# A change to a kernel

A Trainium2 kernel in raw Bass. Each change is traced through the code before it is run; then its result is given, and at the end why.

## The inputs

From the reference program:

~~~python
D_MODEL = 1024
BATCH = 1
SEQ = 512
DEPTH = 1
N_Q_HEADS = 8
N_KV_HEADS = 2
Q_PER_KV = N_Q_HEADS // N_KV_HEADS
HEAD_DIM = D_MODEL // 16
WINDOW = 128
BLOCK = 128
BRANCH_WIDTH = D_MODEL // 2
KV_WIDTH = N_KV_HEADS * HEAD_DIM
LRU_BLOCKS = 8
LRU_BLOCK_DIM = BRANCH_WIDTH // LRU_BLOCKS
CONV_WIDTH = 4
CONV_PAD = (2, 1)
LRU_C = 8.0
SSM_GROUP = 16
SSM_GROUPS = BRANCH_WIDTH // SSM_GROUP
SSM_STATE = 64
N_BRANCH = 3
IN_COLS = BRANCH_WIDTH + 2 * KV_WIDTH + 3 * BRANCH_WIDTH + N_BRANCH * D_MODEL
N_GROUPS = 4
EXPERTS_PER_GROUP = 4
TOP_K = 2
D_EXPERT = D_MODEL // 4
NORM_EPS = 1e-6
MASK_VALUE = -1e30
kernel_name = 'hybrid_gated_swa_rglru_s5_hmoe'
~~~

The reference program's inputs, by name, type and shape:

~~~text
x: float32 [1, 512, 1024]
norm1_g: float32 [1, 1024]
w_in: float32 [1, 1024, 5376]
attn_sink: float32 [1, 8]
lru_conv_w: float32 [1, 4, 512]
lru_conv_b: float32 [1, 512]
lru_w_r: float32 [1, 2, 8, 64, 64]
lru_b_r: float32 [1, 2, 512]
lru_w_i: float32 [1, 2, 8, 64, 64]
lru_b_i: float32 [1, 2, 512]
lru_lambda: float32 [1, 2, 512]
ssm_a_re: float32 [1, 2, 32, 64]
ssm_a_im: float32 [1, 2, 32, 64]
ssm_log_step: float32 [1, 2, 32]
ssm_b_re: float32 [1, 2, 32, 64, 16]
ssm_b_im: float32 [1, 2, 32, 64, 16]
ssm_c_re: float32 [1, 32, 16, 64]
ssm_c_im: float32 [1, 32, 16, 64]
ssm_d: float32 [1, 512]
ssm_w_glu: float32 [1, 512, 1024]
ssm_b_glu: float32 [1, 1024]
w_branch: float32 [1, 3, 512, 1024]
w_out: float32 [1, 1024, 1024]
norm2_g: float32 [1, 1024]
moe_w_group: float32 [1, 1024, 4]
moe_b_group: float32 [1, 4]
moe_w_expert: float32 [1, 1024, 16]
moe_b_expert: float32 [1, 16]
moe_w1: float32 [1, 4, 4, 1024, 256]
moe_w3: float32 [1, 4, 4, 1024, 256]
moe_w2: float32 [1, 4, 4, 256, 1024]
final_norm_g: float32 [1024]
~~~

## The kernel

This version passes the check below. Parts that the changes do not touch are left out, as marked.

~~~python
import numpy as np
import concourse.bass as bass
from concourse import mybir
from contextlib import ExitStack
T, D = 512, 1024
P = 128
NT, KT = T // P, D // P
NQ, NKV, HD = 8, 2, 64
GQ = NQ // NKV
BW = D // 2
CT = BW // P
NBR = 3
COL_K, COL_V = BW, BW + NKV * HD
COL_XR = BW + 2 * NKV * HD
COL_GR, COL_U = COL_XR + BW, COL_XR + 2 * BW
COL_GATE = COL_XR + 3 * BW
CONV = 4
LB = 64
LRU_C = 8.0
G, C, N = 32, 16, 64
L = 8
NC = T // L
GP = G // 2
E, FE, NGRP = 16, 256, 4
SLAB = 2048
ROUND = E * P
MAXR = T // P
KC = 4
KC_K = KT // KC
EPS = 1e-6
NEG = -1e30
SCALE = HD ** -0.5
K_ID, K_DIST, K_TRI, K_ONE, K_E128, K_REV, K_DLT, K_END = 0, 128, 512, 640, 768, 784, 800, 816
R_G1, R_CW, R_CB, R_BR, R_BI, R_LAM, R_BG, R_END = 0, 8, 24, 28, 36, 44, 52, 60
def constants():
    c = np.zeros((P, K_END), np.float32)
    p = np.arange(P)
# ... lines 38 to 49 left out
    def __init__(self, size):
        self.size, self.jobs = size, []
    def add(self, key, by):
        self.jobs.append((key, by))
    def index(self, key):
        return next(n for n, (k, _) in enumerate(self.jobs) if k == key)
    def emptied(self, n):
        by = self.jobs[n][1]
        return by, sum(1 for _, b in self.jobs[:n + 1] if b == by)
def key_blocks(nb):
    lo, hi = max(0, nb - 1), min(NT - 1, nb + 1)
    return lo, hi - lo + 1
SSM_STEPS = {
# ... lines 63 to 67 left out
C_POWERS = {(0, 0): 0, (0, 2): 1, (0, 6): 2, (2, 1): 3}
def gates_order():
    order = [("u", n) for n in range(CT)] + [("xr", n) for n in range(CT)] + ["k", "v"]
    order += [("gr", n) for n in range(CT)] + [("q", n) for n in range(CT)]
    return order + [("g", b, d) for b in (1, 0, 2) for d in range(KT)]
def plan():
# ... lines 74 to 90 left out
    for ct in range(CT):
        for j in range(2):
            big.add(("gr" if ct < 2 else "q", 2 * (ct % 2) + j), "a")
        for g4 in range(4):
            tp.add(("w", ct, g4), "a")
        for h in range(2):
            sc.add(("st", 2 * ct + h), "v")
        for i in range(GQ if ct == CT - 1 else 0):
            sc.add(("s", 0, i), "v")
        for w in range(2):
# ... lines 101 to 103 left out
    for d in range(KT):
        for i in range(GQ if d + 1 < KT else 0):
            sc.add(("s", d + 1, i), "v")
        for k in range(key_blocks(d // 2)[1]):
# ... lines 108 to 112 left out
    for b in (0, 2):
        for d in range(KT):
            big.add(("g", b, d), "a")
            if b == 0:
                big.add(("p", 0, d), "v")
            for step, ct in SSM_STEPS.get((b, d), []):
                if step == "K":
                    sc.add(("kf", ct), "v")
                    sc.add(("kb", ct), "v")
                if step == "Y1":
                    for h in range(2):
                        big.add(("y1", ct, h), "a")
                if step == "Y2":
                    tp.add(("y2", ct, 0), "v")
                    tp.add(("y2", ct, 1), "v")
                if step == "Y3":
                    tp.add(("y3", ct), "a")
    for n in range(CT):
# ... lines 131 to 143 left out
def hybrid_block(nc, x, norm1_g, w_in, attn_sink, conv_w, conv_b, w_r, b_r, w_i, b_i, lam,
                 a_re, a_im, log_step, b_re, b_im, c_re, c_im, d_skip, w_glu, b_glu, w_branch,
                 w_out, norm2_g, w_group, b_group, w_expert, b_expert, w1, w3, w2, final_g,
                 consts, token_ids, out, probe=None):
    f32, i32, f32r = mybir.dt.float32, mybir.dt.int32, mybir.dt.float32r
    ALU, ACT, AX = mybir.AluOpType, mybir.ActivationFunctionType, mybir.AxisListType
    MUL, ADD, SUB, MAX = ALU.mult, ALU.add, ALU.subtract, ALU.max
    BIG, TP, SC = plan()
    ORDER = gates_order()
    POOL_SPLITS = 12
    ctx = ExitStack()
    with ctx:
        def sb(name, shape, dt=f32):
            return ctx.enter_context(nc.sbuf_tensor(name, shape, dt))
        def sem(name):
            return ctx.enter_context(nc.semaphore(name))
        def bc(ap, axis, n):
            a = ap.unsqueeze(axis)
            shape = list(a.shape)
            shape[axis] = n
            return a.broadcast_to(shape)
        NSLOT = MAXR * ROUND
        slot_table = nc.dram_tensor("slot_table", [NSLOT + 2 * P, 2], i32, kind="Internal").ap()
        hn2_rows = nc.dram_tensor("hn2_rows", [T, D], f32, kind="Internal").ap()
        pair_rows = nc.dram_tensor("pair_rows", [2 * T, D], f32, kind="Internal").ap()
        HS = SLAB // 2
        WR, WP, WL = 2, 2, 8
        cst = sb("cst", [P, K_END])
        tok = sb("tok", [P, 2, NT, 2], i32)
        prm = sb("prm", [P, R_END])
        with ExitStack() as early:
            hnh = early.enter_context(nc.sbuf_tensor("hnh", [P, KT, T], f32r))
            hnl = early.enter_context(nc.sbuf_tensor("hnl", [P, KT, T], f32r))
            wplain = early.enter_context(nc.sbuf_tensor("wplain", [P, WP, HS], f32))
            wraw = early.enter_context(nc.sbuf_tensor("wraw", [P, WR, HS], f32))
            wh = early.enter_context(nc.sbuf_tensor("wh", [P, 2, HS], f32r))
            wl = early.enter_context(nc.sbuf_tensor("wl", [P, 2, HS], f32r))
        xres = sb("xres", [P, NT, D])
        h2 = sb("h2", [P, NT, D])
        with ExitStack() as experts:
            w13h = experts.enter_context(nc.sbuf_tensor("w13h", [P, 2, KT, FE], f32r))
            w13l = experts.enter_context(nc.sbuf_tensor("w13l", [P, 2, KT, FE], f32r))
            xgTh = experts.enter_context(nc.sbuf_tensor("xgTh", [P, 2, KT, P], f32r))
            xgTl = experts.enter_context(nc.sbuf_tensor("xgTl", [P, 2, KT, P], f32r))
        wlate = sb("wlate", [P, WL, HS])
        mix = sb("mix", [P, NT * D])
        act = sb("act", [P, 2 * CT * T])
        late = sb("late", [P, 2176])
        xrp = sb("xrp", [P, CT * (T + CONV - 1)])
        xc = sb("xc", [P, CT * T])
        r1 = sb("r1", [P, 6 * SLAB])
        X = sb("X", [P, 4 * GP * (NC + 1)])
        U = sb("U", [P, G * NC])
        bb = sb("bb", [P, 4, GP, C])
        cc = sb("cc", [P, 2, GP, C])
        pw = sb("pw", [P, 2, L + 1, 2 * GP])
        aa = sb("aa", [P, 2, 4, GP])
        sm = sb("sm", [P, 96])
        lt = sb("lt", [P, 4, 8])
        dskip = sb("dskip", [2 * C, GP])
        dd = sb("dd", [2 * C, GP, C])
        slot_i = sb("slot_i", [P, 2, NT], i32)
        idx = sb("idx", [P, 4, 2], i32)
        ntot = sb("ntot", [1, 1], i32)
        ident = cst[:, K_ID:K_ID + P]
        xt = r1[:, 0:4096].rearrange("p (t d) -> p t d", t=NT)
        xs = r1[:, 4096:8192].rearrange("p (t d) -> p t d", t=NT)
        mixed = mix[:, :].rearrange("p (k t) -> p k t", k=KT)
        oatt, olru = [act[:, i * 2048:(i + 1) * 2048].rearrange("p (c t) -> p c t", c=CT) for i in range(2)]
        ossm = U[:, :].rearrange("p (c t) -> p c t", c=CT)
        branch_in = (oatt, olru, ossm)
        uT = olru
# ... lines 216 to 255 left out
        bge = X[:, 2208:2228]
        blank = X[:, 2240:2368].bitcast(i32).rearrange("p (n c) -> p n c", c=2)
        h2T = late[:, 0:2048].rearrange("p (b k s) -> p b k s", b=2, k=KT)
        pair = (h2, mix[:, :].rearrange("p (t d) -> p t d", t=NT))
# ... lines 260 to 275 left out
        banks = {"big": [ctx.enter_context(nc.psum_tensor(f"big{i}", [P, 512], f32)) for i in range(4)],
                 "tp": [ctx.enter_context(nc.psum_tensor(f"tp{i}", [P, 512], f32)) for i in range(2)],
                 "sc": [ctx.enter_context(nc.psum_tensor(f"sc{i}", [P, 512], f32)) for i in range(2)]}
# ... lines 279 to 283 left out
        raw_in, plain_in, last_in = ([sem(f"{name}_in{i}") for i in range(n)]
                                     for name, n in (("raw", WR), ("plain", WP), ("last", WL)))
        x_hi = sem("x_hi")
        hi_ready, lo_pool, lo_dve = sem("hi_ready"), sem("lo_pool"), sem("lo_dve")
# ... lines 288 to 304 left out
        w13_hi, w13_lo, w13_used, idx_in, xg_in = sem("w13_hi"), sem("w13_lo"), sem("w13_used"), sem("idx_in"), [sem("xg_in0"), sem("xg_in1")]
        xg_turned, rows_hi, rows_lo, hid_full, silu_done, hh_ready = sem("xg_turned"), sem("rows_hi"), sem("rows_lo"), sem("hid_full"), sem("silu_done"), sem("hh_ready")
        hT_full, hT_ready, y_full, yb_a, yb_v = sem("hT_full"), sem("hT_ready"), sem("y_full"), sem("yb_a"), sem("yb_v")
        rows_out = [sem("rows_out0"), sem("rows_out1")]
# ... lines 309 to 313 left out
        def in_slab(key, col):
            raw_slabs.append((key, [(lambda w: w.rearrange("p (k c) -> p k c", k=KT), w_in_v[:, :, col:col + P])]))
        def q_slab(i):
            raw_slabs.append((("q", i), [
                (lambda w, h=h: w.rearrange("p (k h c) -> p k h c", k=KT, h=2)[:, :, h, :],
                 w_in_v[:, :, (h * GQ + i) * HD:(h * GQ + i + 1) * HD]) for h in range(2)]))
        def branch_slab(slabs, b, n):
            cols = slice(n * 256, n * 256 + 256)
            if b:
                parts = [(lambda w: w.rearrange("p (k c) -> p k c", k=CT),
                          w_branch[b].rearrange("(k p) c -> p k c", p=P)[:, :, cols])]
            else:
                parts = [(lambda w, h=h: w[h * HD:(h + 1) * HD].rearrange("p (k c) -> p k c", k=CT),
                          w_branch[0, h * GQ * HD:(h + 1) * GQ * HD].rearrange("(k p) c -> p k c", p=HD)[:, :, cols])
                         for h in range(2)]
            slabs.append((("p", b, n), parts))
# ... lines 330 to 349 left out
        def slab_count(slabs, n, slots):
            return 16 * sum(len(slabs[m][1]) for m in range(n % slots, n + 1, slots))
        def index_of(slabs, key):
            return next(n for n, (k, _) in enumerate(slabs) if k == key)
        def lo_done(m):
            return (lo_pool, m + 1) if m < POOL_SPLITS else (lo_dve, m - POOL_SPLITS + 1)
        def split_lo(eng, tensor_tensor, m):
            eng.wait_ge(hi_ready, m + 1)
            tensor_tensor(wl[:, m % 2, :], wraw[:, m % WR, :], wh[:, m % 2, :].bitcast(f32), SUB).then_inc(lo_done(m)[0], 1)
        def pe_bank(eng, ring, key):
            r = rings[ring]
            n = r.index(key)
            if n >= r.size:
                by, count = r.emptied(n - r.size)
                eng.wait_ge(free[ring, by], count)
            return banks[ring][n % r.size]
        def full_bank(eng, ring, key):
            r = rings[ring]
            n = r.index(key)
            eng.wait_ge(full[ring], n + 1)
            return banks[ring][n % r.size]
        def emptied(ring, key):
            by, count = rings[ring].emptied(rings[ring].index(key))
            return free[ring, by], count
        def slab_last_job(key):
            if key[0] == "p":
                return BIG.index(("p", key[1], 2 * key[2] + 1))
            if key[0] == "wo":
                return BIG.index(("wo", NT - 1, key[1]))
            if key[0] == "z":
                return BIG.index(("z0", key[1]))
            return BIG.index(key)
        block = ctx.enter_context(nc.Block())
        @block.sync
        def _(sp):
            for t in range(NT):
                sp.dma_start(xt[:, t, :], x[t * P:(t + 1) * P, :]).then_inc(x_in, 16)
            def load_slab(slabs, n, slots, ring, done):
                for shape, src in slabs[n][1]:
                    sp.dma_start(shape(ring[:, n % slots, :]), src).then_inc(done[n % slots], 16)
            def load_plain(n):
                if n >= WP:
                    sp.wait_ge(full["big"], slab_last_job(plain_slabs[n - WP][0]) + 1)
                load_slab(plain_slabs, n, WP, wplain, plain_in)
# ... lines 394 to 411 left out
            def expert_w13(e, h):
                for j, w in enumerate((w1, w3)):
                    src = w[bass.ds(e, 1)].rearrange("o (k p) f -> p (o k) f", p=P)
                    sp.dma_start(w13[h][:, j], src).then_inc(ew_in[3 * h + j], 16)
            def expert_w2(e, h):
                src = w2[bass.ds(e, 1)].rearrange("o (k p) f -> p (o k) f", p=P)
                sp.dma_start(w2s[h], src).then_inc(ew_in[3 * h + 2], 16)
# ... lines 419 to 422 left out
            for t in range(NT):
                sp.wait_ge(h2_ready, t + 1)
                sp.dma_start(hn2_rows[t * P:(t + 1) * P, :], h2[:, t, :]).then_inc(h2_out, 16)
            sp.wait_ge(w13_lo, KC)
            expert_w13(2, 0)
            sp.wait_ge(n_ready, 1)
            rest = sp.value_load(ntot[0:1, 0:1], min_val=E - 4, max_val=MAXR * E - 4)
            with sp.Fori(2, rest + 2, 2) as g:
                for h in range(2):
                    sp.wait_ge(w13_lo, (g + h) * KC)
                    expert_w13((g + (h + 1)) % E, 1 - h)
                    sp.wait_ge(y_full, g + (h - 1))
                    expert_w2((g + h) % E, h)
            sp.wait_ge(w13_lo, (rest + 2) * KC)
            expert_w13(E - 1, 1)
            sp.wait_ge(y_full, rest + 1)
            expert_w2(E - 2, 0)
            sp.wait_ge(y_full, rest + 2)
            expert_w2(E - 1, 1)
            sp.wait_ge(rows_out[0], rest * 8 + 32)
            sp.wait_ge(rows_out[1], rest * 8 + 32)
            sp.wait_ge(n_ready, 1)
            pairs = pair_rows.rearrange("(t p c) d -> t p c d", p=P, c=2)
# ... lines 446 to 453 left out
        def _(pool):
            steps = [0]
            def link(ins):
                steps[0] += 1
                ins.then_inc(pool_step, 1)
                pool.wait_ge(pool_step, steps[0])
# ... lines 460 to 462 left out
            for m in range(POOL_SPLITS):
                split_lo(pool, nc.gpsimd.tensor_tensor, m)
                if m == 1:
                    pool.wait_ge(full["tp"], TP.index(("x", KT - 1)) + 1)
                for h in range(2 * m - 2, 2 * m) if 1 <= m <= NQ // 2 else ():
                    nc.gpsimd.tensor_scalar(btab[:, h, :], cst[:, K_DIST:K_DIST + 3 * P],
                                            float(2.0 ** (-8.0 * (h + 1) / NQ)), None, MUL).then_inc(btab_ready, 1)
            pool.wait_ge(s5_tab, 1)
            pool.wait_ge(full["tp"], TP.index(("c", 1)) + 1)
            for ct in range(CT):
# ... lines 473 to 475 left out
                for d in range(2):
                    cols = slice(d * GP + 4 * ct, d * GP + 4 * ct + 4)
                    def power(r):
                        rows = pw[:, r, L - 1::-1, cols] if d == 0 else pw[:, r, 0:L, cols]
                        return bc(rows.rearrange("p j g -> p g j"), 3, C)
                    def b_of(r):
                        return bc(bb[:, 2 * d + r, 4 * ct:4 * ct + 4, :], 2, L)
# ... lines 483 to 490 left out
            pool.wait_ge(*emptied("sc", ("st", KT - 1)))
            with pool.Fori(1, NC - 1, 2) as s0:
                for h in range(2):
                    s = s0 + h
# ... lines 495 to 518 left out
            pool.wait_ge(zero_ready, 2)
            pool.dma_start(slot_table[0:NSLOT].rearrange("(p n) c -> p n c", p=P), blank).then_inc(slot_zero, 16)
            pool.wait_ge(slot_zero, 16)
            pool.wait_ge(full["big"], BIG.index(("wo", NT - 1, 1)) + 1)
            for c in range(KC):
                pool.wait_ge(w13_hi, c + 1)
                nc.gpsimd.tensor_tensor(w13l[:, :, KC_K * c:KC_K * (c + 1)], w13[0][:, :, KC_K * c:KC_K * (c + 1)],
                                        w13h[:, :, KC_K * c:KC_K * (c + 1)].bitcast(f32), SUB).then_inc(w13_lo, 1)
            pool.wait_ge(slots_ready, 2)
            for c in range(2):
                for t in range(NT):
                    pool.indirect_dma_start(slot_table, bass.IndirectOffsetOnAxis(ap=slot_i[:, c, t:t + 1], axis=0),
                                            tok[:, c, t, :], None).then_inc(slot_out, 16)
            pool.wait_ge(slot_out, 16 * 2 * NT)
            pool.wait_ge(h2_out, 16 * NT)
            pool.wait_ge(n_ready, 1)
            rest = pool.value_load(ntot[0:1, 0:1], min_val=E - 4, max_val=MAXR * E - 4)
            def gather(i, h, b):
                pool.dma_start(idx[:, b, :], slot_table[bass.ds(i * P, P), :]).then_inc(idx_in, 16)
                pool.wait_ge(idx_in, i * 16 + 16)
                pool.sem_inc(pool_pass, 1)
                pool.indirect_dma_start(xg[:, h, :], None, hn2_rows,
                                        bass.IndirectOffsetOnAxis(ap=idx[:, b, 0:1], axis=0)).then_inc(xg_in[h], 16)
            def scatter(i, h, b):
                pool.wait_ge(yb_a, i + 1)
                pool.wait_ge(yb_v, i + 1)
                pool.sem_inc(pool_pass, 1)
                pool.indirect_dma_start(pair_rows, bass.IndirectOffsetOnAxis(ap=idx[:, b, 1:2], axis=0), yb[:, h, :], None,
                                        bounds_check=2 * T - 1, oob_is_err=False).then_inc(rows_out[h], 16)
            gather(0, 0, 0)
            gather(1, 1, 1)
            with pool.Fori(0, rest, 4) as g:
                for j in range(4):
                    pool.wait_ge(xg_turned, g + (j + 1))
                    gather(g + (j + 2), j % 2, (j + 2) % 4)
                    scatter(g + j, j % 2, j)
            for j in range(4):
                if j < 2:
                    pool.wait_ge(xg_turned, rest + (j + 1))
                    gather(rest + (j + 2), j % 2, (j + 2) % 4)
                scatter(rest + j, j % 2, j)
        @block.tensor
        def _(pe):
            mmul = nc.tensor.matmul
            def turn(dst, src, n=P):
                return nc.tensor.transpose(dst, src, cst[0:n, K_ID:K_ID + n])
            def plain_weights(key):
                slabs, slots, ring, done = ((last_slabs, WL, wlate, last_in) if key[0] != "p" or key[1] == 2 else
                                            (plain_slabs, WP, wplain, plain_in))
                n = index_of(slabs, key)
                pe.wait_ge(done[n % slots], slab_count(slabs, n, slots))
                return ring[:, n % slots, :]
            def split_weights(key):
                m = ORDER.index(key)
                pe.wait_ge(*lo_done(m))
                return [w[:, m % 2, :].rearrange("p (k c) -> p k c", k=KT) for w in (wh, wl)]
            def channels(key, w, rhs, ks):
                bank = pe_bank(pe, "big", key)
                for k in range(ks):
                    ins = mmul(bank[:, :], w[:, k, :], rhs[:, k, :], start=(k == 0), stop=(k == ks - 1))
                ins.then_inc(full["big"], 1)
            def project(key):
                w = split_weights(key)
                bank = pe_bank(pe, "big", key)
                for k in range(KT):
                    mmul(bank[:, :], w[0][:, k, :], hnh[:, k, :], start=(k == 0), stop=False)
                    mmul(bank[:, :], w[0][:, k, :], hnl[:, k, :], start=False, stop=False)
                    ins = mmul(bank[:, :], w[1][:, k, :], hnh[:, k, :], start=False, stop=(k == KT - 1))
                ins.then_inc(full["big"], 1)
            def branch(b, d):
                w = plain_weights(("p", b, d // 2)).rearrange("p (k c) -> p k c", k=CT)
                channels(("p", b, d), w[:, :, (d % 2) * P:(d % 2 + 1) * P], branch_in[b], CT)
# ... lines 591 to 636 left out
            def scores(u):
                nb, h = u // 2, u % 2
                lo, n = key_blocks(nb)
                rows = slice(h * HD, (h + 1) * HD)
                for i in range(GQ):
                    bank = pe_bank(pe, "sc", ("s", u, i))
                    mmul(bank[:, 0:n * P], qT[rows, i, nb * P:(nb + 1) * P], kT[rows, lo * P:(lo + n) * P],
                         start=True, stop=True).then_inc(full["sc"], 1)
            pe.wait_ge(lru_w_in, 16 * 8)
            for ct in range(CT):
                for j in range(2):
                    project(("gr" if ct < 2 else "q", 2 * (ct % 2) + j))
                pe.wait_ge(wn_ready, 2 * ct + 2)
                for g4 in range(4):
# ... lines 651 to 700 left out
            def ssm_kernels(ct):
                pe.wait_ge(cp_ready, 2 * ct + 2)
                pe.wait_ge(bbd_ready, 2 * ct + 2)
                for name, d, off in (("kf", 0, 0), ("kb", 1, C)):
                    bank = pe_bank(pe, "sc", (name, ct))
                    for g4 in range(4):
                        for r in range(2):
                            ins = mmul(bank[0:2 * C, g4 * P:(g4 + 1) * P],
                                       bbd[:, 2 * d + r, g4].rearrange("p h c -> p (h c)"),
                                       cp[:, ct % 2, 2 * d + r, g4, off:off + P], start=(r == 0), stop=(r == 1))
                    ins.then_inc(full["sc"], 1)
# ... lines 712 to 728 left out
            def ssm_to_chunks(ct):
                pe.wait_ge(*emptied("big", ("y1", ct, 1)))
                for half in range(2):
                    bank = pe_bank(pe, "tp", ("y2", ct, half))
                    for g in range(4):
                        ins = turn(bank[0:NC, g * P:(g + 1) * P], y1[:, 4 * half + g, :])
                    ins.then_inc(full["tp"], 1)
            def ssm_to_channels(ct):
                for half in range(2):
                    pe.wait_ge(*emptied("tp", ("y2", ct, half)))
                bank = pe_bank(pe, "tp", ("y3", ct))
                for j in range(L):
                    ins = turn(bank[:, j * NC:(j + 1) * NC], y2[:, j].rearrange("p g c -> p (g c)"), NC)
                ins.then_inc(full["tp"], 1)
            steps = {"K": ssm_kernels, "Y1": ssm_products, "Y2": ssm_to_chunks, "Y3": ssm_to_channels}
            pe.wait_ge(*emptied("big", ("pv", KT - 1)))
            for b in (0, 2):
                for d in range(KT):
                    project(("g", b, d))
                    if b == 0:
                        branch(0, d)
                    for step, ct in SSM_STEPS.get((b, d), []):
                        if step in steps:
                            steps[step](ct)
            pe.wait_ge(*emptied("tp", ("y3", CT - 1)))
            for n in range(CT):
# ... lines 755 to 761 left out
            def turn_h2(t):
                pe.wait_ge(h2_ready, t + 1)
                for half in range(2):
                    bank = pe_bank(pe, "tp", ("h2", t, half))
                    for k in range(4):
                        ins = turn(bank[:, k * P:(k + 1) * P], h2[:, t, (4 * half + k) * P:(4 * half + k + 1) * P])
                    ins.then_inc(full["tp"], 1)
            def logits(t):
                for half in range(2):
                    pe.wait_ge(*emptied("tp", ("h2", t, half)))
                for k in range(KT):
                    ins = mmul(lb[:, t * (NGRP + E):(t + 1) * (NGRP + E)], h2T[:, t % 2, k, :], wge[:, k, :],
                               start=(k == 0), stop=(k == KT - 1))
                ins.then_inc(full["sc"] if t == NT - 1 else logits_done, 1)
            for t in range(NT):
                for h in range(2):
# ... lines 778 to 795 left out
            for t in range(NT + 1):
                for i in range(min(t + 1, NT)):
                    m = K_TRI if i == t else K_ONE
                    ins = mmul(rb[:, t * E:(t + 1) * E], cst[:, m:m + P], rt[7][:, i, :],
                               start=(i == 0), stop=(i == min(t, NT - 1)))
            ins.then_inc(full["sc"], 1)
            pe.wait_ge(n_ready, 1)
            rest = pe.value_load(ntot[0:1, 0:1], min_val=E - 4, max_val=MAXR * E - 4)
            def turn_rows(i, h, first):
                pe.wait_ge(xg_in[h], (i + (2 - h)) * 8)
                if not first:
                    pe.wait_ge(rows_lo, i)
                for k in range(KT):
                    ins = turn(banks["tp"][k // 4][:, (k % 4) * P:(k % 4 + 1) * P], xg[:, h, k * P:(k + 1) * P])
                ins.then_inc(xg_turned, 1)
            def hidden(i, h, first):
                pe.wait_ge(rows_lo, i + 1)
                if not first:
                    pe.wait_ge(hh_ready, i)
                bank = banks["sc"][0][:, :].rearrange("p (w f) -> p w f", w=2)
                for c in range(KC):
                    pe.wait_ge(w13_lo, i * KC + (c + 1))
                    for k in range(KC_K * c, KC_K * (c + 1)):
                        mmul(bank, xgTh[:, h, k, :], w13h[:, :, k], start=(k == 0), stop=False)
                        mmul(bank, xgTh[:, h, k, :], w13l[:, :, k], start=False, stop=False)
                        ins = mmul(bank, xgTl[:, h, k, :], w13h[:, :, k], start=False, stop=(k == KT - 1))
                    ins.then_inc(hid_full if c == KC - 1 else w13_used, 1)
            def outputs(i, h, second):
                pe.wait_ge(hh_ready, i + 1)
                for k in range(2):
                    ins = turn(banks["sc"][1][:, k * P:(k + 1) * P], hh[:, h, k * P:(k + 1) * P])
                ins.then_inc(hT_full, 1)
                pe.wait_ge(ew_in[3 * h + 2], (i + (2 - h)) * 8)
                pe.wait_ge(hT_ready, i + 1)
                if not second:
                    pe.wait_ge(yb_a, i - 1)
                    pe.wait_ge(yb_v, i - 1)
                w = w2s[h]
                for q in range(2):
                    for k in range(2):
                        ins = mmul(banks["big"][2 * h + q][:, :], hT[:, h, k, :], w[:, k, q * 512:(q + 1) * 512],
                                   start=(k == 0), stop=(k == 1))
                ins.then_inc(y_full, 1)
            turn_rows(0, 0, True)
            hidden(0, 0, True)
            turn_rows(1, 1, False)
            outputs(0, 0, True)
            hidden(1, 1, False)
            turn_rows(2, 0, False)
            outputs(1, 1, True)
            hidden(2, 0, False)
            with pe.Fori(3, rest + 3, 2) as g:
                for i, h in ((g, 1), (g + 1, 0)):
                    turn_rows(i, h, False)
                    outputs(i - 1, 1 - h, False)
                    hidden(i, h, False)
            turn_rows(rest + 3, 1, False)
            outputs(rest + 2, 0, False)
            hidden(rest + 3, 1, False)
            outputs(rest + 3, 1, False)
        @block.scalar
        def _(act_e):
            steps = [0]
            fn = nc.scalar.activation
            def link(ins):
                steps[0] += 1
                ins.then_inc(act_step, 1)
                act_e.wait_ge(act_step, steps[0])
            def emptying(ring, ins):
                ins.then_inc(free[ring, "a"], 1)
# ... lines 866 to 879 left out
            load(sink, attn_sink.partition_broadcast(P)).then_inc(prow_in, 16)
            load(dskip[:, :], d_skip.rearrange("(g q) -> q g", q=2 * C), allow_slow_non_contiguous=True).then_inc(dskip_in, 16)
            for w, src in enumerate((w_r, w_i)):
                for h in range(2):
# ... lines 884 to 903 left out
            def split_hi(m):
                if m < len(ORDER):
                    act_e.wait_ge(raw_in[m % WR], slab_count(raw_slabs, m, WR))
                    fn(wh[:, m % 2, :], wraw[:, m % WR, :], ACT.Copy).then_inc(hi_ready, 1)
            def projected(key, dst, f, **more):
                bank = full_bank(act_e, "big", key)
                emptying("big", fn(dst, bank[:, :], f, **more))
                split_hi(ORDER.index(key) + 2)
# ... lines 912 to 935 left out
            def softmax_exp(u):
                n = key_blocks(u // 2)[1]
                b = u % 2
                act_e.wait_ge(s_max, u + 1)
                for i in range(GQ):
                    fn(prs[b][:, i, 0:n * P], prs[b][:, i, 0:n * P], ACT.Exp, bias=anm[:, b, i:i + 1],
                       accum_out=asum[:, b, i:i + 1])
                fn(aes[:, b, :], aes[:, b, :], ACT.Exp).then_inc(s_exp, 1)
# ... lines 944 to 971 left out
            def gate(b, d):
                n = gate_n[0]
                gate_n[0] += 1
                if b == 2:
                    dst = sgate[:, d, :]
                else:
                    if n >= 2:
                        act_e.wait_ge(gate_used, n - 1)
                    dst = gbuf[:, n % 2, :]
                projected(("g", b, d), dst, ACT.Sigmoid)
# ... lines 982 to 994 left out
            def ssm_matrices(ct):
                act_e.wait_ge(kx_ready, ct + 1)
                for j in range(L):
                    for h in range(2):
                        load(mms[ct][j * C:(j + 1) * C].rearrange("p (g h) m -> p g h m", h=2)[:, :, h, :],
                             kx[h * C:(h + 1) * C, :, (L - 1 - j) * C:(L - 1 - j) * C + P]).then_inc(mm_in, 16)
            def ssm_products(ct):
                for h in range(2):
                    bank = full_bank(act_e, "big", ("y1", ct, h))
                    if ct:
                        act_e.wait_ge(full["tp"], TP.index(("y2", ct - 1, 1)) + 1)
                    emptying("big", fn(y1.rearrange("p (g h) k -> p g h k", h=2)[:, :, h, :],
                                       bank[:, 0:4 * NC].rearrange("p (g k) -> p g k", g=4), ACT.Copy))
            def ssm_to_channels(ct):
                bank = full_bank(act_e, "tp", ("y3", ct))
                emptying("tp", fn(xcv[:, ct, :].rearrange("p (k j) -> p j k", j=L),
                                  bank[:, :].rearrange("p (j k) -> p j k", j=L), ACT.Gelu_apprx_tanh))
            steps_of = {"M": ssm_matrices, "Y1": ssm_products, "Y3": ssm_to_channels}
            for b in (0, 2):
                for d in range(KT):
                    gate(b, d)
                    for step, ct in SSM_STEPS.get((b, d), []):
                        if step in steps_of:
                            steps_of[step](ct)
            for n in range(CT):
                bank = full_bank(act_e, "big", ("z1", n))
# ... lines 1021 to 1025 left out
            def h2_turned(t):
                bank = full_bank(act_e, "tp", ("h2", t, 0))
                if t >= 2:
                    act_e.wait_ge(logits_done, t - 1)
                emptying("tp", fn(h2T[:, t % 2, 0:4], bank[:, :].rearrange("p (k s) -> p k s", k=4), ACT.Copy))
# ... lines 1031 to 1038 left out
            h2_turned(NT - 1)
            def rows_in(i, h, second):
                act_e.wait_ge(xg_turned, i + 1)
                if not second:
                    act_e.wait_ge(hid_full, i - 1)
                for q in range(2):
                    fn(xgTh[:, h, 4 * q:4 * q + 4, :], banks["tp"][q][:, :].rearrange("p (k s) -> p k s", k=4),
                       ACT.Copy).then_inc(rows_hi, 1)
            def w13_parts(i, h, c, first=False):
                if c == 0:
                    act_e.wait_ge(ew_in[3 * h], (i + (2 - h)) * 8)
                    act_e.wait_ge(ew_in[3 * h + 1], (i + (2 - h)) * 8)
                if not first:
                    if c == KC - 1:
                        act_e.wait_ge(hid_full, i)
                    else:
                        act_e.wait_ge(w13_used, i * (KC - 1) + (c + 2 - KC))
                fn(w13h[:, :, KC_K * c:KC_K * (c + 1)], w13[h][:, :, KC_K * c:KC_K * (c + 1)], ACT.Copy).then_inc(w13_hi, 1)
            def silu(i, h, second):
                act_e.wait_ge(hid_full, i + 1)
                if not second:
                    act_e.wait_ge(hh_ready, i - 1)
                fn(sg[:, h, :], banks["sc"][0][:, 0:FE], ACT.Silu).then_inc(silu_done, 1)
            def rows_done(i, h):
                act_e.wait_ge(y_full, i + 1)
                act_e.wait_ge(rows_out[h], (i - h) * 8)
                fn(yb[:, h, 0:512], banks["big"][2 * h][:, :], ACT.Copy).then_inc(yb_a, 1)
            act_e.wait_ge(w_arg, 1)
            fn(rg[3], rg[2], ACT.Exp).then_inc(w_exp, 1)
            act_e.wait_ge(w_arg, 2)
            fn(rs[8], rs[7], ACT.Exp).then_inc(w_exp, 1)
            for c in range(KC):
                w13_parts(0, 0, c, first=True)
            act_e.wait_ge(n_ready, 1)
            rest = act_e.value_load(ntot[0:1, 0:1], min_val=E - 4, max_val=MAXR * E - 4)
            act_e.wait_ge(full["sc"], SC.index("rank") + 1)
            def step(i, h, second, first=False, last=False):
                rows_in(i, h, second)
                if not first:
                    rows_done(i - 1, 1 - h)
                if not last:
                    for c in range(KC - 1):
                        w13_parts(i + 1, 1 - h, c)
                silu(i, h, second)
                if not last:
                    w13_parts(i + 1, 1 - h, KC - 1)
            step(0, 0, True, first=True)
            step(1, 1, True)
            step(2, 0, False)
            with act_e.Fori(3, rest + 3, 2) as g:
                for i, h in ((g, 1), (g + 1, 0)):
                    step(i, h, False)
            step(rest + 3, 1, False, last=True)
            rows_done(rest + 3, 1)
            for t in range(NT):
                act_e.wait_ge(acc_ready, t + 1)
                fn(act[:, t * D:(t + 1) * D], xres[:, t, :], ACT.Square, accum_out=ssq3[:, t:t + 1]).then_inc(out_sq, 1)
                act_e.wait_ge(mean_ready, 2 + NT + t)
                fn(rstd3[:, t:t + 1], ssq3[:, t:t + 1], ACT.Sqrt).then_inc(out_root, 1)
        @block.vector
        def _(dve):
            steps = [0]
            tt, ts, stt = nc.vector.tensor_tensor, nc.vector.tensor_scalar, nc.vector.scalar_tensor_tensor
            def link(ins):
                steps[0] += 1
                ins.then_inc(dve_step, 1)
                dve.wait_ge(dve_step, steps[0])
            def emptying(ring, ins):
                ins.then_inc(free[ring, "v"], 1)
# ... lines 1108 to 1217 left out
            def rest_of(key):
                if ORDER.index(key) + 2 < len(ORDER):
                    split_lo(dve, tt, ORDER.index(key) + 2)
# ... lines 1221 to 1236 left out
            def softmax_scale(u):
                n = key_blocks(u // 2)[1]
                b = u % 2
                dve.wait_ge(s_exp, u + 1)
                link(tt(ard[:, b, :], asum[:, b, :], aes[:, b, :], ADD))
                link(nc.vector.reciprocal(ard[:, b, :], ard[:, b, :]))
                for i in range(GQ):
                    ins = ts(prs[b][:, i, 0:n * P], prs[b][:, i, 0:n * P], ard[:, b, i:i + 1], None, MUL)
                ins.then_inc(s_prob, 1)
# ... lines 1246 to 1310 left out
                    def power(r):
                        rows = pw[:, r, 0:L + 1, cols] if d == 0 else pw[:, r, L::-1, cols]
                        return bc(rows.rearrange("p j g -> p g j"), 3, C)
                    def c_of(r):
                        return bc(cc[:, r, 4 * ct:4 * ct + 4, :], 2, L + 1)
# ... lines 1316 to 1327 left out
            def lag_kernels(ct):
                kf = full_bank(dve, "sc", ("kf", ct))[0:2 * C, :].rearrange("p (g m) -> p g m", g=4)
                kb = full_bank(dve, "sc", ("kb", ct))[0:2 * C, :].rearrange("p (g m) -> p g m", g=4)
                if ct:
                    dve.wait_ge(mm_in, 16 * 2 * L * ct)
                link(nc.vector.tensor_copy(kx[:, :, (L - 1) * C:], kf))
                emptying("sc", tt(kx[:, :, (L - 1) * C:L * C], kx[:, :, (L - 1) * C:L * C], kb[:, :, (L - 1) * C:], ADD))
                emptying("sc", nc.vector.tensor_copy(kx[:, :, 0:(L - 1) * C], kb[:, :, 0:(L - 1) * C]))
                dve.wait_ge(*emptied("sc", ("kb", ct)))
                tt(kx[:, :, (L - 1) * C:L * C], kx[:, :, (L - 1) * C:L * C], dd[:, 4 * ct:4 * ct + 4, :], ADD).then_inc(kx_ready, 1)
            def ssm_to_chunks(ct):
                for half in range(2):
                    if ct and half == 0:
                        dve.wait_ge(full["tp"], TP.index(("y3", ct - 1)) + 1)
                    bank = full_bank(dve, "tp", ("y2", ct, half))
                    emptying("tp", nc.vector.tensor_copy(
                        y2[:, :, 4 * half:4 * half + 4, :].rearrange("p j g c -> p g j c"),
                        bank[0:NC, :].rearrange("p (g j c) -> p g j c", g=4, j=L)))
            link(nc.vector.memset(xrp[:, 1024:1536], 0.0))
            for b in (0, 2):
                for d in range(KT):
                    if (b, d) != (0, 0):
                        rest_of(("g", 0, d - 1) if b == 0 else ("g", 2, d - 1) if d else ("g", 0, KT - 1))
                    if (b, d) in C_POWERS:
                        c_powers(C_POWERS[b, d])
                    if b == 0:
                        gated(0, d)
                    for step, ct in SSM_STEPS.get((b, d), []):
                        if step == "K":
                            lag_kernels(ct)
                        if step == "Y2":
                            ssm_to_chunks(ct)
            for n in range(CT):
# ... lines 1361 to 1369 left out
            def h2_turned(t):
                bank = full_bank(dve, "tp", ("h2", t, 1))
                if t >= 2:
                    dve.wait_ge(logits_done, t - 1)
                emptying("tp", nc.vector.tensor_copy(h2T[:, t % 2, 4:8], bank[:, :].rearrange("p (k s) -> p k s", k=4)))
# ... lines 1375 to 1394 left out
            def top(mask, values, peak, score, rank, n):
                link(nc.vector.tensor_reduce(peak, values, AX.X, MAX))
                link(tt(score, values, bc(peak, 2, n), ALU.is_equal))
                link(tt(score, score, bc(cst[:, K_REV:K_REV + n], 1, NT), MUL))
                link(nc.vector.tensor_reduce(rank, score, AX.X, MAX))
                link(tt(mask, score, bc(rank, 2, n), ALU.is_equal))
# ... lines 1401 to 1432 left out
            nc.vector.tensor_copy(ntot[0:1, 0:1], rounds).then_inc(n_ready, 1)
            link(tt(rt[8], rt[8], rt[9], ADD))
            link(tt(rt[8], rt[8], bc(cst[:, K_E128:K_E128 + E], 1, NT), ADD))
            for c, mask in enumerate((rt[3], rt[5])):
                link(tt(rt[10], rt[8], mask, MUL))
                link(nc.vector.tensor_reduce(rs[5], rt[10], AX.X, ADD))
                nc.vector.tensor_copy(slot_i[:, c, :], rs[5]).then_inc(slots_ready, 1)
                dve.wait_ge(slots_ready, c + 1)
            rest = dve.value_load(ntot[0:1, 0:1], min_val=E - 4, max_val=MAXR * E - 4)
            def rows_in(i, h, second):
                for q in range(2):
                    dve.wait_ge(rows_hi, i * 2 + (q + 1))
                    ins = tt(xgTl[:, h, 4 * q:4 * q + 4, :], banks["tp"][q][:, :].rearrange("p (k s) -> p k s", k=4),
                             xgTh[:, h, 4 * q:4 * q + 4, :].bitcast(f32), SUB)
                ins.then_inc(rows_lo, 1)
            def w13_parts(i, h, c):
                dve.wait_ge(w13_hi, i * KC + (c + 1))
                tt(w13l[:, :, KC_K * c:KC_K * (c + 1)], w13[h][:, :, KC_K * c:KC_K * (c + 1)],
                   w13h[:, :, KC_K * c:KC_K * (c + 1)].bitcast(f32), SUB).then_inc(w13_lo, 1)
            def gated_hidden(i, h):
                dve.wait_ge(silu_done, i + 1)
                tt(hh[:, h, :], banks["sc"][0][:, FE:2 * FE], sg[:, h, :], MUL).then_inc(hh_ready, 1)
            def hidden_turned(i, h):
                dve.wait_ge(hT_full, i + 1)
                nc.vector.tensor_copy(hT[:, h].rearrange("p k s -> p (k s)"), banks["sc"][1][:, 0:2 * P]).then_inc(hT_ready, 1)
            def rows_done(i, h):
                dve.wait_ge(y_full, i + 1)
                dve.wait_ge(rows_out[h], (i - h) * 8)
                nc.vector.tensor_copy(yb[:, h, 512:1024], banks["big"][2 * h + 1][:, :]).then_inc(yb_v, 1)
            def step(i, h, second, first=False, last=False):
                rows_in(i, h, second)
                if not first:
                    hidden_turned(i - 1, 1 - h)
                    rows_done(i - 1, 1 - h)
                if not last:
                    for c in range(KC - 1):
                        w13_parts(i + 1, 1 - h, c)
                gated_hidden(i, h)
                if not last:
                    w13_parts(i + 1, 1 - h, KC - 1)
            dve.wait_ge(w13_lo, KC)
            step(0, 0, True, first=True)
            step(1, 1, True)
            step(2, 0, False)
            with dve.Fori(3, rest + 3, 2) as g:
                for i, h in ((g, 1), (g + 1, 0)):
                    step(i, h, False)
            step(rest + 3, 1, False, last=True)
            hidden_turned(rest + 3, 1)
            rows_done(rest + 3, 1)
            for t in range(NT):
                dve.wait_ge(yg_in[t], 32)
                for c in range(2):
                    src = pair[c][:, t, :]
                    ins = stt(xres[:, t, :], src, rs[11 + c][:, t:t + 1], xres[:, t, :], MUL, ADD)
                    if c:
                        ins.then_inc(acc_ready, 1)
                    else:
                        link(ins)
                dve.wait_ge(out_sq, t + 1)
# ... lines 1493 to 1496 left out
_LAYERED = ["norm1_g", "w_in", "attn_sink", "lru_conv_w", "lru_conv_b", "lru_w_r", "lru_b_r", "lru_w_i", "lru_b_i",
# ... lines 1498 to 1500 left out
def kernel(**inputs):
    import concourse.bacc as bacc
    from concourse.bass_utils import run_bass_kernel_spmd
    arrays = {"x": inputs["x"][0]}
# ... lines 1505 to 1513 left out
    for name, a in arrays.items():
        a = np.ascontiguousarray(a)
        ins[f"in_{name}"] = a
        args.append(nc.dram_tensor(f"in_{name}", a.shape, mybir.dt.from_np(a.dtype), kind="ExternalInput").ap())
    args.append(nc.dram_tensor("out_0", (T, D), mybir.dt.float32, kind="ExternalOutput").ap())
# ... lines 1519 to 1522 left out
~~~

## The check

Each version is built for the chip and then run in the instruction-level simulator with its race detector on. The run must end, and the outputs must be finite and agree with the reference within bounds. A version can fail by a data race, a semaphore race, a deadlock, NaN or inf, wrong values, a read of memory that it has not written, or a refusal by the build. The simulator fills memory that was never written with NaN and refuses most reads of bytes that still belong to an earlier tile.

## Change 1, to the kernel above

~~~diff
--- before.py
+++ after.py
@@ -25,6 +25,7 @@
 SLAB = 2048
 ROUND = E * P
 MAXR = T // P
+IW = 8
 KC = 4
 KC_K = KT // KC
 EPS = 1e-6
@@ -163,7 +164,7 @@
             shape[axis] = n
             return a.broadcast_to(shape)
         NSLOT = MAXR * ROUND
-        slot_table = nc.dram_tensor("slot_table", [NSLOT + 2 * P, 2], i32, kind="Internal").ap()
+        slot_table = nc.dram_tensor("slot_table", [NSLOT + IW * P, 2], i32, kind="Internal").ap()
         hn2_rows = nc.dram_tensor("hn2_rows", [T, D], f32, kind="Internal").ap()
         pair_rows = nc.dram_tensor("pair_rows", [2 * T, D], f32, kind="Internal").ap()
         HS = SLAB // 2
@@ -203,7 +204,7 @@
         dskip = sb("dskip", [2 * C, GP])
         dd = sb("dd", [2 * C, GP, C])
         slot_i = sb("slot_i", [P, 2, NT], i32)
-        idx = sb("idx", [P, 4, 2], i32)
+        idx = sb("idx", [P, IW, 2], i32)
         ntot = sb("ntot", [1, 1], i32)
         ident = cst[:, K_ID:K_ID + P]
         xt = r1[:, 0:4096].rearrange("p (t d) -> p t d", t=NT)
@@ -547,16 +548,19 @@
                                         bounds_check=2 * T - 1, oob_is_err=False).then_inc(rows_out[h], 16)
             gather(0, 0, 0)
             gather(1, 1, 1)
-            with pool.Fori(0, rest, 4) as g:
-                for j in range(4):
+            for i in range(IW - 2):
+                if i >= 2:
+                    scatter(i - 2, i % 2, i - 2)
+                pool.wait_ge(xg_turned, i + 1)
+                gather(i + 2, i % 2, i + 2)
+            with pool.Fori(IW - 2, rest + 2, IW) as g:
+                for j in range(IW):
+                    scatter(g + (j - 2), j % 2, (j + IW - 4) % IW)
                     pool.wait_ge(xg_turned, g + (j + 1))
-                    gather(g + (j + 2), j % 2, (j + 2) % 4)
-                    scatter(g + j, j % 2, j)
+                    pool.wait_ge(rows_out[j % 2], (g + (j - j % 2 + 4 - IW)) * 8)
+                    gather(g + (j + 2), j % 2, j)
             for j in range(4):
-                if j < 2:
-                    pool.wait_ge(xg_turned, rest + (j + 1))
-                    gather(rest + (j + 2), j % 2, (j + 2) % 4)
-                scatter(rest + j, j % 2, j)
+                scatter(rest + j, j % 2, (j + IW - 4) % IW)
         @block.tensor
         def _(pe):
             mmul = nc.tensor.matmul
@@ -820,11 +824,14 @@
                         mmul(bank, xgTh[:, h, k, :], w13l[:, :, k], start=False, stop=False)
                         ins = mmul(bank, xgTl[:, h, k, :], w13h[:, :, k], start=False, stop=(k == KT - 1))
                     ins.then_inc(hid_full if c == KC - 1 else w13_used, 1)
-            def outputs(i, h, second):
+            def turn_hidden(i, h, first):
                 pe.wait_ge(hh_ready, i + 1)
+                if not first:
+                    pe.wait_ge(hT_ready, i)
                 for k in range(2):
                     ins = turn(banks["sc"][1][:, k * P:(k + 1) * P], hh[:, h, k * P:(k + 1) * P])
                 ins.then_inc(hT_full, 1)
+            def outputs(i, h, second):
                 pe.wait_ge(ew_in[3 * h + 2], (i + (2 - h)) * 8)
                 pe.wait_ge(hT_ready, i + 1)
                 if not second:
@@ -836,22 +843,29 @@
                         ins = mmul(banks["big"][2 * h + q][:, :], hT[:, h, k, :], w[:, k, q * 512:(q + 1) * 512],
                                    start=(k == 0), stop=(k == 1))
                 ins.then_inc(y_full, 1)
+            def step(i, h):
+                hidden(i, h, False)
+                turn_rows(i + 1, 1 - h, False)
+                outputs(i - 1, 1 - h, False)
+                turn_hidden(i, h, False)
             turn_rows(0, 0, True)
             hidden(0, 0, True)
             turn_rows(1, 1, False)
-            outputs(0, 0, True)
+            turn_hidden(0, 0, True)
             hidden(1, 1, False)
             turn_rows(2, 0, False)
+            outputs(0, 0, True)
+            turn_hidden(1, 1, False)
+            hidden(2, 0, False)
+            turn_rows(3, 1, False)
             outputs(1, 1, True)
-            hidden(2, 0, False)
+            turn_hidden(2, 0, False)
             with pe.Fori(3, rest + 3, 2) as g:
-                for i, h in ((g, 1), (g + 1, 0)):
-                    turn_rows(i, h, False)
-                    outputs(i - 1, 1 - h, False)
-                    hidden(i, h, False)
-            turn_rows(rest + 3, 1, False)
+                step(g, 1)
+                step(g + 1, 0)
+            hidden(rest + 3, 1, False)
             outputs(rest + 2, 0, False)
-            hidden(rest + 3, 1, False)
+            turn_hidden(rest + 3, 1, False)
             outputs(rest + 3, 1, False)
         @block.scalar
         def _(act_e):
@@ -1073,21 +1087,21 @@
             rest = act_e.value_load(ntot[0:1, 0:1], min_val=E - 4, max_val=MAXR * E - 4)
             act_e.wait_ge(full["sc"], SC.index("rank") + 1)
             def step(i, h, second, first=False, last=False):
-                rows_in(i, h, second)
-                if not first:
-                    rows_done(i - 1, 1 - h)
-                if not last:
-                    for c in range(KC - 1):
-                        w13_parts(i + 1, 1 - h, c)
+                for c in range(0 if last else KC - 1):
+                    w13_parts(i + 1, 1 - h, c)
                 silu(i, h, second)
                 if not last:
                     w13_parts(i + 1, 1 - h, KC - 1)
+                    rows_in(i + 1, 1 - h, first)
+                if not first:
+                    rows_done(i - 1, 1 - h)
+            rows_in(0, 0, True)
             step(0, 0, True, first=True)
             step(1, 1, True)
             step(2, 0, False)
             with act_e.Fori(3, rest + 3, 2) as g:
-                for i, h in ((g, 1), (g + 1, 0)):
-                    step(i, h, False)
+                step(g, 1, False)
+                step(g + 1, 0, False)
             step(rest + 3, 1, False, last=True)
             rows_done(rest + 3, 1)
             for t in range(NT):
@@ -1439,7 +1453,7 @@
                 nc.vector.tensor_copy(slot_i[:, c, :], rs[5]).then_inc(slots_ready, 1)
                 dve.wait_ge(slots_ready, c + 1)
             rest = dve.value_load(ntot[0:1, 0:1], min_val=E - 4, max_val=MAXR * E - 4)
-            def rows_in(i, h, second):
+            def rows_in(i, h):
                 for q in range(2):
                     dve.wait_ge(rows_hi, i * 2 + (q + 1))
                     ins = tt(xgTl[:, h, 4 * q:4 * q + 4, :], banks["tp"][q][:, :].rearrange("p (k s) -> p k s", k=4),
@@ -1459,26 +1473,25 @@
                 dve.wait_ge(y_full, i + 1)
                 dve.wait_ge(rows_out[h], (i - h) * 8)
                 nc.vector.tensor_copy(yb[:, h, 512:1024], banks["big"][2 * h + 1][:, :]).then_inc(yb_v, 1)
-            def step(i, h, second, first=False, last=False):
-                rows_in(i, h, second)
-                if not first:
-                    hidden_turned(i - 1, 1 - h)
-                    rows_done(i - 1, 1 - h)
-                if not last:
-                    for c in range(KC - 1):
-                        w13_parts(i + 1, 1 - h, c)
+            def step(i, h, first=False, last=False):
+                for c in range(0 if last else KC - 1):
+                    w13_parts(i + 1, 1 - h, c)
                 gated_hidden(i, h)
                 if not last:
                     w13_parts(i + 1, 1 - h, KC - 1)
+                    rows_in(i + 1, 1 - h)
+                if not first:
+                    rows_done(i - 1, 1 - h)
+                hidden_turned(i, h)
             dve.wait_ge(w13_lo, KC)
-            step(0, 0, True, first=True)
-            step(1, 1, True)
-            step(2, 0, False)
+            rows_in(0, 0)
+            step(0, 0, first=True)
+            step(1, 1)
+            step(2, 0)
             with dve.Fori(3, rest + 3, 2) as g:
-                for i, h in ((g, 1), (g + 1, 0)):
-                    step(i, h, False)
-            step(rest + 3, 1, False, last=True)
-            hidden_turned(rest + 3, 1)
+                step(g, 1)
+                step(g + 1, 0)
+            step(rest + 3, 1, last=True)
             rows_done(rest + 3, 1)
             for t in range(NT):
                 dve.wait_ge(yg_in[t], 32)
~~~

### Trace

1. Hunks in order.
- `IW = 8` is added; `slot_table` gains `IW * P` tail rows instead of `2 * P`; `idx` becomes `[P, 8, 2]`.
- Pool: `scatter(i-2)` now precedes `gather(i+2)`, over eight `idx` slots, with a new wait on `rows_out`. Semaphores: `xg_turned`, `rows_out`, `idx_in`, `yb_a`, `yb_v`.
- PE: `outputs` is split into `turn_hidden` (`sc[1]`) and `outputs` (the big banks); new order through `step`.
- ACT and DVE: `rows_in` moves one job earlier, `rows_done` to the step's end; DVE `hidden_turned(i)` moves into step i.

2. Trip count: is `Fori(IW - 2, rest + 2, IW)` exact? It needs rest = 4 mod 8. The `rounds` lines are left out. The printed facts: `ROUND = E * P`, slots get `K_E128` added per expert, job i uses expert `i % E`, and the bounds run from `E - 4` to `MAXR * E - 4`. A round therefore holds 16 jobs, and whole rounds give rest 12, 28, 44, 60, all 4 mod 8. If rest were only a multiple of 4, such as 16, the pool would wait for `xg_turned` 21 with 20 turns made. The layout points to multiples of 16, so this stays a small residue.

3. Pool by hand, rest = 12. Opening gathers put jobs 0 and 1 in slots 0 and 1. The Python loop i = 0..5 gathers 2..7 into slots 2..7 and scatters 0..3 from slots 0..3. The single trip g = 6: j = 0 scatters job 4 from slot (0+4)%8 = 4 and gathers job 8 into slot 0; j = 7 scatters job 11 from slot 3 and gathers job 15 into slot 7. The tail scatters 12..15 from slots 4..7. All 16 jobs appear once. For rest = 28 a middle trip g = 14 gathers 16..23 into slots 0..7, and the last, g = 22, gathers 24..31. Slots agree with job mod 8.

4. Can a gather overwrite `idx` while a scatter still reads it? At position i the gather takes the slot of job i-6. The wait is `(g + (j - j % 2 + 4 - IW)) * 8`, equal to (i-h-4)*8. Jobs of parity h through i-6 number (i-4-h)/2, times 16: the same value. At i = 6 it is 16, the first scatter; at i = 13, (13-1-4)*8 = 64, jobs 1, 3, 5, 7. Exact.

5. Could partial increments of two scatters meet that wait? The Trainium skill's DMA page warns that two DMAs in flight on one semaphore can fill a count early. Before `scatter(i-2)`, `yb_a` and `yb_v` reach i-1, and `rows_done(i-2)` first waits `rows_out[h] >= (i-2-h)*8`, meaning every scatter of that parity through i-4 is complete. Only scatter i-2 can be outstanding, and the new threshold is already exceeded. No ambiguity. `idx_in` is awaited after each index load. `xg_in[h]` has one gather in flight: `xg_turned >= i+1` means the previous one on that half was consumed, which also protects `xg`.

6. Table bounds. Real reads end at job 63, rows below 8192, which `blank` initializes. If the bound of g is taken as rest+1 = 61, then `g + (j + 2)` reaches 70, ending at row 71*128 = 9088, below 8192+1024 = 9216. `idx` grows 32 bytes per partition.

7. PE coverage. Prologue: `hidden` 0, 1, 2; `turn_rows` 0..3; `turn_hidden` 0..2; `outputs` 0, 1. Loop step(i), i = 3..rest+2, does hidden i, rows i+1, outputs i-1, turn_hidden i. The tail does hidden rest+3, outputs rest+2, turn_hidden rest+3, outputs rest+3. Each job once; halves agree since rest is even.

8. PSUM banks. `tp`: `turn_rows(i+1)` waits `rows_lo >= i+1`, whose DVE reads come after ACT's `rows_hi`. `sc[0]`: `hidden(i)` waits `hh_ready >= i`; gated_hidden(i-1) itself followed `silu_done`. `sc[1]`: `turn_hidden(i)` has the new `hT_ready >= i`. For job 0 it waits only `hh_ready >= 1`, after DVE's routing work in program order; no printed DVE line reads `sc[1]` between `n_ready` and that. `big`: `outputs(i)` waits yb >= i-1 from both readers; the two jobs left unwaited lie on different bank pairs or have been emptied.

9. Does the earlier `rows_in(i+1)` overwrite operands still in use? Its half was read by hidden(i-1); ACT waits `hid_full >= i`. The skipped case is `rows_in(1, 1, first)` in step 0, a fresh half. DVE's `xgTl` write follows `rows_hi`, so it inherits that order. `w13h` chunk c of job i+1 waits `w13_used` 3i+c+1, chunk c of hidden(i); the last chunk waits `hid_full` i+1. DVE's `w13l` follows through `w13_hi`.

10. `hT[:, h]`: hidden_turned(i) overwrites what outputs(i-2) read. `hT_full` i+1 comes from turn_hidden(i), behind outputs(i-1) on PE, and the Trainium skill's TensorE page states matmuls complete in program order. DVE has also waited `y_full >= i` in rows_done(i-1). `hh[:, h]`: gated_hidden(i) follows DVE's `hT_full >= i-1`, so turn_hidden(i-2) has finished. `sg` is held by `hh_ready >= i-1`. `yb` is held by `rows_out`.

11. Deadlock, first jobs. PE hidden 0 and turn_rows 1; ACT prepares weights 1, silu 0, rows 1; DVE follows with gated 0, rows 1, then hidden_turned 0 after turn_hidden 0. PE hidden 1 has rows 1 and weights 1. turn_rows 2 needs gather 2, which needs only `xg_turned` 1. outputs 0 has `hT_ready` 1, and rows_done 0 follows; turn_hidden 1 then meets hidden_turned 1.

12. Deadlock, middle i. ACT rows_in(i+1) needs turn_rows(i+1), after hidden(i) but before outputs(i-1). That turn needs gather(i+1), placed after scatter(i-3), whose rows_done(i-3) ended in step i-2. outputs(i-1) needs hidden_turned(i-1), the previous DVE step. rows_done(i-1) also needs scatter(i-3), issued before gather(i+1). No edge runs forward.

13. SP against the new order: iteration i waits `w13_lo` i*KC, loads weights i+1, waits `y_full` i-1, loads w2 of i. Weights i+1, wanted in step i, need earlier outputs only through i-3; w2 of i-1, wanted by outputs(i-1), needs `y_full` i-2 from step i-1. No cycle. The final iteration and loads match: `y_full` rest+2 comes from outputs(rest+1) in the last loop step.

14. Python and operands: DVE `rows_in` has two arguments at both call sites; ACT passes three. No new operand kind, engine or dtype appears; `turn_hidden` reuses the former transpose.

15. Forecast: a pass. The riskiest access is the reuse of an `idx` slot by gather(i+2) while a scatter may read it; the new `rows_out` wait closes it exactly. What remains is the unseen rounding of `rounds`.

Verdict before the run: it passes the check (chance of passing: 88 in 100).

### Result

The version passed the check.

## Why change 1 passed

A near version failed with a data race:

~~~text
RaceCondition: Single-core race (core 0)
WRITE(idx) without proper synchronization with prior op READ(idx) that updates rows_out0 to 16, but this WRITE only waited on rows_out0 >= 0. The current op is SDMA packets on SWDGE queue 0 (qPoolDynamic) engines 0,1,2,3,4,5,6,7,8,9,10,11,12,13,14,15 (#24 on engine 0).
Prior Instruction I-595 :  PL DMACopy out=[dt.float32@pair_rows_set:[[1024, 1024], [1, 1024]]] in=[dt.float32@U_set:[[2048, 128], [1, 1024]], dt.int32@idx_set+1:[[8, 128], [1, 1]], R[Pool_val_1023_593]] queue=qPoolDynamic mode=Copy oob_is_err=False cce_op=AluOpType.bypass single_packet=False ant_dge_precooked=False  update:S[rows_out0]+=16
[cut]
~~~

From that version to this one:

~~~diff
--- before.py
+++ after.py
@@ -26,4 +26,5 @@
 ROUND = E * P
 MAXR = T // P
+IW = 8
 KC = 4
 KC_K = KT // KC
@@ -164,5 +165,5 @@
             return a.broadcast_to(shape)
         NSLOT = MAXR * ROUND
-        slot_table = nc.dram_tensor("slot_table", [NSLOT + 3 * P, 2], i32, kind="Internal").ap()
+        slot_table = nc.dram_tensor("slot_table", [NSLOT + IW * P, 2], i32, kind="Internal").ap()
         hn2_rows = nc.dram_tensor("hn2_rows", [T, D], f32, kind="Internal").ap()
         pair_rows = nc.dram_tensor("pair_rows", [2 * T, D], f32, kind="Internal").ap()
@@ -204,5 +205,5 @@
         dd = sb("dd", [2 * C, GP, C])
         slot_i = sb("slot_i", [P, 2, NT], i32)
-        idx = sb("idx", [P, 4, 2], i32)
+        idx = sb("idx", [P, IW, 2], i32)
         ntot = sb("ntot", [1, 1], i32)
         ident = cst[:, K_ID:K_ID + P]
@@ -548,14 +549,17 @@
             gather(0, 0, 0)
             gather(1, 1, 1)
-            for i in range(2):
+            for i in range(IW - 2):
+                if i >= 2:
+                    scatter(i - 2, i % 2, i - 2)
                 pool.wait_ge(xg_turned, i + 1)
-                gather(i + 2, i, i + 2)
-            with pool.Fori(2, rest + 2, 4) as g:
-                for j in range(4):
-                    scatter(g + (j - 2), j % 2, j)
+                gather(i + 2, i % 2, i + 2)
+            with pool.Fori(IW - 2, rest + 2, IW) as g:
+                for j in range(IW):
+                    scatter(g + (j - 2), j % 2, (j + IW - 4) % IW)
                     pool.wait_ge(xg_turned, g + (j + 1))
+                    pool.wait_ge(rows_out[j % 2], (g + (j - j % 2 + 4 - IW)) * 8)
                     gather(g + (j + 2), j % 2, j)
             for j in range(4):
-                scatter(rest + j, j % 2, j)
+                scatter(rest + j, j % 2, (j + IW - 4) % IW)
         @block.tensor
         def _(pe):
~~~

The likeliest break was slot reuse in `idx`. An indirect DMA reads its offsets from `idx` after issue, so a later load into that slot needs an ordering.

The near version, with four slots, issued `scatter(g + (j - 2), j % 2, j)` and then `gather(g + (j + 2), j % 2, j)`: the same slot, with only an `xg_turned` wait between. Its first trip scatters job 0 from slot 0 and loads job 4 there. The message fits: READ at `idx_set+1`, row step 8, raising `rows_out0` to 16, while the WRITE waited only for 0.

Here eight slots make position i reload the slot of job i-6, while the scatter just issued is i-2. The line `pool.wait_ge(rows_out[j % 2], (g + (j - j % 2 + 4 - IW)) * 8)` asks for 16 at i = 6, job 0's scatter. `rows_done` with `yb_a` already implies it, so the larger reuse distance carries most of the repair. The eight-slot ring without that wait was not run.

In the older passing loop, `gather(i+1)` and its `idx_in` wait stood between `scatter(i-2)` and the reuse. Likely that protected it: the DMA page says that, within one queue of one SDMA engine, a later descriptor's completion means earlier reads ended.

The deciding rule, no overwrite before the reader's completion is ordered, comes from the message.

On a chip. No chip run of this version is shown, and a pass in the simulator leaves that open.

The trace in hindsight. Steps 3 to 5 decided it: slots equal job mod 8, the reused slot is job i-6's, and (i-h-4)*8 gives 16 at i = 6 and 64 at i = 13. All recount correctly.

Step 13 is false in "`y_full` i-2 from step i-1": `outputs(i-3)` raises that count, in PE step i-2. No cycle follows.

Step 2 rested on the left-out `rounds` lines; the pass settles only the trip count its own input produced, and other counts are not run. Step 8 rested partly on unseen DVE lines and on the big banks having "been emptied" without a quoted line.

To carry over. When a gather/scatter ring over an index buffer is reordered, compute for each index load which scatter last read that slot, and find the completion wait that covers it; issue order on the queue alone does not.
